# A change to a kernel

A Trainium2 kernel in Tile. Each change is traced through the code before it is run; then its result is given, and at the end why.

## The inputs

From the reference program:

~~~python
D_MODEL = 1024
BATCH = 1
SEQ = 256
DEPTH = 1
NSA_HEADS = 8
NSA_GROUPS = 2
NSA_HPG = NSA_HEADS // NSA_GROUPS
HEAD_DIM = 64
NSA_DIM = NSA_HEADS * HEAD_DIM
NSA_KV_DIM = NSA_GROUPS * HEAD_DIM
CMP_BLOCK = 32
CMP_STRIDE = 16
CMP_HIDDEN = 256
SEL_BLOCK = 64
SEL_TOPN = 16
WINDOW = 512
Q_BLOCK = 128
SEL_Q_BLOCK = 32
FORCE_BONUS = 1.0e4
ATTN_SCALE = HEAD_DIM ** -0.5
RWKV_HEADS = 8
RWKV_HEAD_DIM = 64
RWKV_DIM = RWKV_HEADS * RWKV_HEAD_DIM
LORA_W = 64
LORA_A = 64
LORA_G = 128
RWKV_GN_EPS = 64e-5
N_BUCKETS = 32
MAX_DISTANCE = 128
PEER_HEADS = 8
N_KEYS = 128
N_EXPERTS = N_KEYS * N_KEYS
PEER_KEY_DIM = 128
PEER_HALF = PEER_KEY_DIM // 2
PEER_TOPK = 16
PEER_TOKEN_BLOCK = 128
ALPHA = (2.0 * DEPTH) ** 0.25
BETA = (8.0 * DEPTH) ** -0.25
LN_EPS = 1e-5
NEG = -1e30
RWKV_COLS = 3 * RWKV_DIM + LORA_W + LORA_A + LORA_G
IN_SIZES = (NSA_DIM,) + (NSA_KV_DIM,) * 6 + (3 * NSA_HEADS, RWKV_COLS, 2 * D_MODEL)
D_IN = int(sum(IN_SIZES))
~~~

The reference program's inputs, by name, type and shape:

~~~text
x: float32 [1, 256, 1024]
ln_in_g: float32 [1024]
ln_in_b: float32 [1024]
rel_bias: float32 [32, 8]
w_in: float32 [1, 1024, 5144]
token_mu: float32 [1, 1792]
cmp_pos: float32 [1, 2, 32, 64]
cmp_w1: float32 [1, 2, 2048, 256]
cmp_b1: float32 [1, 2, 256]
cmp_w2: float32 [1, 2, 256, 64]
cmp_b2: float32 [1, 2, 64]
rwkv_w0: float32 [1, 512]
rwkv_w2: float32 [1, 64, 512]
rwkv_a0: float32 [1, 512]
rwkv_a2: float32 [1, 64, 512]
rwkv_g2: float32 [1, 128, 512]
rwkv_k_k: float32 [1, 512]
rwkv_k_a: float32 [1, 512]
rwkv_r_k: float32 [1, 8, 64]
rwkv_lnx_g: float32 [1, 512]
rwkv_lnx_b: float32 [1, 512]
w_o_nsa: float32 [1, 512, 1024]
w_o_rwkv: float32 [1, 512, 1024]
w_out: float32 [1, 1024, 1024]
ln_mix_g: float32 [1, 1024]
ln_mix_b: float32 [1, 1024]
peer_w_query: float32 [1, 1024, 1024]
peer_sub_keys: float32 [1, 8, 2, 128, 64]
peer_u: float32 [1, 16384, 1024]
peer_v: float32 [1, 16384, 1024]
ln_ffn_g: float32 [1, 1024]
ln_ffn_b: float32 [1, 1024]
~~~

## The kernel

This version passes the check below. Parts that the changes do not touch are left out, as marked.

~~~python
import math
from contextlib import ExitStack
import numpy as np
import concourse.bass as bass
import concourse.tile as tile
from concourse import mybir
from concourse._compat import with_exitstack
F32 = mybir.dt.float32
F32R = mybir.dt.float32r
I32 = mybir.dt.int32
U32 = mybir.dt.uint32
AF = mybir.ActivationFunctionType
OP = mybir.AluOpType
AX = mybir.AxisListType
S, D, P = 256, 1024, 128
NT = S // P
KD = D // P
NP = 4
D_IN = 5144
ALPHA = 2.0 ** 0.25
LN_EPS = 1e-5
GN_EPS = 64e-5
NEG = -1e30
DEC = -math.exp(-0.5)
GC0 = 0.044715
GC1 = math.sqrt(2.0 / math.pi)
LEVELS = 7
NG, NT2 = 7, 4
SIDE0, SIDE1 = 24, 2
C_LO, C_G, C_K, C_R, C_V, C_KC, C_VC, C_Q, C_KS, C_KW, C_MG = 0, 1, 2, 6, 10, 14, 15, 16, 20, 21, 22
N_CH = 38
PRM = ["w0", "a0", "k_k", "k_a", "lnx_g", "lnx_b", "r_k"]
CA = [("ident", 128), ("prm", 44), ("lnT", 32)]
CBK = [("bones", 128), ("lora", 512), ("g2", 512), ("lvl", LEVELS * 128), ("scan1", NP * 129)]
CCK = [("flip", 128), ("cm31", 1), ("gsel", 8), ("pos", 32), ("cw2", 256), ("rbd", 32), ("CB", 256)]
CD = [("sk", 1024), ("iota", 16)]
PACKS = [("ca", CA), ("cb", CBK), ("cc", CCK), ("cd", CD)]
def _tables():
    c = {}
    c["ident"] = np.eye(P, dtype=np.float32)
    c["flip"] = c["ident"][::-1]
    c["bones"] = np.kron(np.eye(2), np.ones((64, 64))).astype(np.float32)
    i = np.arange(P)
    lv = np.zeros((P, LEVELS, P), np.float32)
    for l in range(LEVELS):
        b = i >> l
        lv[:, l, :] = ((b[:, None] >> 1) == (b[None, :] >> 1)) & (b[:, None] == b[None, :] + 1)
    c["lvl"] = lv.reshape(P, -1)
    s1 = np.ones((P, NP, 129), np.float32)
    s1[:, :, 0] = 0.0
    c["scan1"] = s1.reshape(P, -1)
    c["cm31"] = (i >= 31).astype(np.float32)[:, None]
    c["gsel"] = (i[:, None] // 16 == np.arange(8)[None, :]).astype(np.float32)
    c["iota"] = np.tile(np.arange(16, dtype=np.float32), (P, 1))
    return c
def _buckets(d):
    d = np.maximum(d, 0)
    large = 16 + (np.log(np.maximum(d, 1).astype(np.float32) / np.float32(16))
                  / np.float32(math.log(128 / 16)) * np.float32(16)).astype(np.int32)
    return np.where(d < 16, d, np.minimum(large, 31))
def layout(inp):
    a = {k: np.asarray(v) for k, v in inp.items()}
    f = np.ascontiguousarray
    o = {}
# ... lines 65 to 80 left out
    cb = np.concatenate([np.arange(896, 1024), np.arange(1152, 1280)])
# ... lines 82 to 102 left out
    rbd = np.zeros((4, 32, 4, 8), np.float32)
# ... lines 104 to 114 left out
                          a["ln_ffn_g"][0], a["ln_ffn_b"][0]], 0))
    s_, t_ = np.arange(P)[:, None], np.arange(P)[None, :]
    am = np.stack([s_ < t_, s_ <= t_], 1)
    o["amask"] = f(am.astype(np.int32))
    u = np.arange(512)
    d = 384 - u - 1
    oh = (np.arange(32)[:, None] == _buckets(d)[None, :]) & (d >= 0)[None, :]
    o["oh1"] = oh.astype(np.float32)
    o["neg1"] = np.tile(np.where(d >= 0, 0.0, NEG).astype(np.float32), (8, 1))
    n = np.arange(16)
# ... lines 125 to 127 left out
    oc = (np.arange(32)[:, None, None] == _buckets(dd)[None]) & ok[None]
    o["oh2"] = f(oc.astype(np.float32).reshape(32, NT, P, 4, 4).transpose(4, 0, 1, 3, 2).reshape(P, NT, 4, P))
    ng = np.where(ok, 0.0, NEG).astype(np.float32).reshape(NT, P, 1, 16).transpose(1, 0, 2, 3)
    c["CB"] = np.broadcast_to(ng, (P, NT, 8, 16)).reshape(P, 256)
    for name, items in PACKS:
        o[name] = f(np.concatenate([c[k] for k, _ in items], 1))
    return o
@with_exitstack
def body(ctx: ExitStack, tc: tile.TileContext, I: dict, out: bass.AP, dbg=None, mark=lambda n: None):
    nc = tc.nc
    V, A, G, T, SY = nc.vector, nc.scalar, nc.gpsimd, nc.tensor, nc.sync
    cp = ctx.enter_context(tc.tile_pool(name="const", bufs=1))
    sb = ctx.enter_context(tc.tile_pool(name="sb", bufs=1))
    bk = ctx.enter_context(tc.tile_pool(name="blk", bufs=1))
    ps = ctx.enter_context(tc.tile_pool(name="psum", bufs=1, space=bass.MemoryType.PSUM))
    dr = ctx.enter_context(tc.tile_pool(name="dram", bufs=1, space=bass.MemoryType.DRAM))
    PSB = {"A": 2, "B": 3, "C": 2, "D": 1}
    def psum(shape, name, tag="C"):
        return ps.tile(shape, F32, name=name, tag=tag, bufs=PSB[tag])
    def gblk(shape, name, dt=F32):
        return bk.tile(shape, dt, name=name, tag="g", bufs=NG)
    def tmp(shape, name, bufs=2):
        return sb.tile(shape, F32, name=name, tag="t_" + name, bufs=bufs)
    def bcast(ap, shape):
        return ap.to_broadcast(shape)
    def t2(shape, name, dt=F32):
        return sb.tile(shape, dt, name=name, tag="t2", bufs=NT2)
    def rt(shape, name):
        return sb.tile(shape, F32, name=name, tag="r_" + name)
    xs = []
    for ti in range(NT):
        x = sb.tile([P, D], F32, name="x", tag="t4", bufs=2)
        (SY, A)[ti].dma_start(x, I["x"][ti * P:(ti + 1) * P, :])
        xs.append(x)
    cs = {}
    def load_pack(name):
        items = dict(PACKS)[name]
        t = cp.tile([P, sum(n for _, n in items)], F32, name=name)
        SY.dma_start(t, I[name])
        off = 0
        for n, w in items:
            cs[n] = t[:, off:off + w]
            off += w
    load_pack("ca")
    ident = cs["ident"]
    prm = cs["prm"]
    mu = prm[:, 0:14]
    pr = {n: prm[:, 14 + 4 * i:18 + 4 * i] for i, n in enumerate(PRM)}
    b2k = prm[:, 42:43]
    lnT = cs["lnT"].rearrange("p (a k) -> p a k", a=4)
    def ln_params(i):
        t = gblk([P, 2, D], "lnp")
        SY.dma_start(t, bass.AP(tensor=I["ln"].tensor, offset=I["ln"].offset + 2 * i * D,
                                ap=[[0, P], [D, 2], [1, D]]))
        return t
# ... lines 183 to 185 left out
        V.tensor_scalar(x, v, eps, None, op0=OP.add)
        oi = o.bitcast(I32)
        V.tensor_scalar(oi, x.bitcast(I32), 1, None, op0=OP.logical_shift_right)
        V.tensor_scalar(oi, oi, -1.0, float(0x5F3759DF), op0=OP.mult, op1=OP.add)
        for _ in range(3):
# ... lines 191 to 197 left out
    def ln_stats(xin, mv):
        st = tmp([P, 2, 6], "lnst")
        xv = xin.rearrange("p (c f) -> p c f", c=2)
        for c in range(2):
            V.bn_stats(st[:, c, :], xv[:, c, :])
        V.bn_aggr(mv, st)
    def layer_norm(xin, o):
        mv = tmp([P, 2], "lnmv")
        ln_stats(xin, mv)
        rs = tmp([P, 1], "lnrs")
        rsqrt_small(rs, mv[:, 1:2], LN_EPS)
        V.tensor_scalar(o, xin, mv[:, 0:1], rs, op0=OP.subtract, op1=OP.mult)
    def copy(i, o, s):
        A.activation(o, s, AF.Copy)
    def transpose_to(dst, src, n, name, tag="C"):
        for k0 in range(0, n, 4):
            m = min(4, n - k0)
            p = psum([P, 4, P], name, tag)
            for k in range(m):
                T.transpose(p[:, k, :], src(k0 + k), ident)
            copy(k0 // 4, dst[:, k0:k0 + m, :], p[:, :m, :])
    def ln_transpose(xn, dst, li):
        for k0 in range(0, KD, 4):
            p = psum([P, 4, P], "pt")
            for k in range(4):
                T.transpose(p[:, k, :], xn[:, (k0 + k) * P:(k0 + k + 1) * P], ident)
            for k in range(4):
                A.activation(dst[:, k0 + k, :], p[:, k, :], AF.Identity, scale=lnT[:, li, k0 + k:k0 + k + 1],
                             bias=lnT[:, li + 1, k0 + k:k0 + k + 1])
    mark('ln_in')
    hs = []
    hd_ = dr.tile([NT, P, D], F32, name="hd")
# ... lines 230 to 232 left out
    for ti in range(NT):
# ... lines 234 to 236 left out
    for ti in range(NT):
        h = sb.tile([P, D], F32, name=f"h{ti}", tag=f"h{ti}")
        V.tensor_scalar(h, xs[ti], mv0[:, ti, 0:1], rs0[:, ti:ti + 1], op0=OP.subtract, op1=OP.mult)
        hs.append(h)
    for ti in range(NT):
        h32 = sb.tile([P, KD, P], F32, name="h32", tag="t4", bufs=2)
        ln_transpose(hs[ti], h32, 0)
        sl = slice(ti * P, (ti + 1) * P)
# ... lines 245 to 248 left out
    def split(hl, w, eng):
        A.activation(hl[0], w, AF.Copy)
        eng.tensor_tensor(hl[1], w, hl[0].bitcast(F32), op=OP.subtract)
    def proj_chunk(p, w, eng):
        hl = gblk([P, 2, KD, P], "hl", F32R)
        split((hl[:, 0], hl[:, 1]), w, eng)
        for k in range(KD):
            T.matmul(p, hl[:, 0, k, :], hTh[:, k, :], start=k == 0, stop=False)
            T.matmul(p, hl[:, 0, k, :], hTl[:, k, :], start=False, stop=False)
            T.matmul(p, hl[:, 1, k, :], hTh[:, k, :], start=False, stop=k == KD - 1)
    def proj_pair(j, eng):
        wa = gblk([P, 2, KD, P], "wa")
        SY.dma_start(wa, I["wa"][j])
        p = psum([P, 2, S], "pp", "A")
        for c in range(2):
            proj_chunk(p[:, c, :], wa[:, c], eng)
        return p
    mark('proj_rw')
    LOG = sb.tile([P, 2, S], F32, name="LOG", tag="LOG")
    KRV = [[sb.tile([P, 4, P], F32, name=f"{n}{ti}", tag=f"{n}{ti}") for n in ("KT", "RT", "VT")]
           for ti in range(NT)]
    for j in range(7):
        p = proj_pair(j, V)
        if j == 1:
            load_pack("cb")
            bones, lora, g2 = cs["bones"], cs["lora"], cs["g2"]
            amask = cp.tile([P, 2, P], I32, name="amask")
            SY.dma_start(amask, I["amask"])
        if j == 3:
            lnp = ln_params(0)
            for ti in range(NT):
                G.tensor_mul(hs[ti], hs[ti], lnp[:, 0, :])
                G.tensor_add(hs[ti], hs[ti], lnp[:, 1, :])
                SY.dma_start(hd_[ti], hs[ti])
        z = sb.tile([P, 2, S + 1], F32, name="z", tag=f"r_Tm{j % 2}")
        V.memset(z[:, :, 0:1], 0.0)
        A.activation(z[:, :, 1:], p, AF.Copy)
        d = sb.tile([P, 2, S], F32, name="zd", tag=f"r_Mm{j % 2}")
        G.tensor_sub(d, z[:, :, 0:S], z[:, :, 1:])
        for c in range(2):
# ... lines 289 to 291 left out
            else:
                for ti in range(NT):
                    o = KRV[ti][(j - 1) // 2][:, 2 * ((j - 1) % 2) + c, :]
                    V.scalar_tensor_tensor(o, d[:, c, ti * P:(ti + 1) * P], m, z[:, c, 1 + ti * P:1 + (ti + 1) * P],
                                           op0=OP.mult, op1=OP.add)
    if dbg:
        dbg("LOG", LOG)
    ASB = [cp.tile([P, 4, 2, 2, P], F32, name=f"ASB{g}") for g in range(2)]
    for g in range(2):
        G.memset(ASB[g].rearrange("p a b c d -> p (a b c d)"), 0.0)
    hp0 = cp.tile([P, 8], F32, name="hp0")
    V.tensor_scalar(hp0[:, 0:4], pr["w0"], 0.5, None, op0=OP.mult)
    V.tensor_scalar(hp0[:, 4:8], pr["a0"], 0.5, None, op0=OP.mult)
    def c4(ap, n=P):
        return bcast(ap[:, :, None], [P, 4, n])
    def rwkv(ti, st_prev):
        sl = slice(ti * P, (ti + 1) * P)
        K, R, Vt = KRV[ti]
        lo = tmp([P, P], "lo", 1)
        A.activation(lo[0:64], LOG[0:64, 0, sl], AF.Tanh)
        A.activation(lo[64:128], LOG[64:128, 0, sl], AF.Copy)
        pw = psum([P, 4, P], "pw", "B")
        pa = psum([P, 4, P], "pa", "B")
        for c in range(4):
            T.matmul(pw[:, c, :], lora[0:64, c * P:(c + 1) * P], lo[0:64], start=True, stop=True)
            T.matmul(pa[:, c, :], lora[64:128, c * P:(c + 1) * P], lo[64:128], start=True, stop=True)
        ld = rt([P, 4, 129], "ld")
        V.memset(ld[:, :, 0:1], 0.0)
        aa = rt([P, 4, P], "aa")
        for c in range(4):
            A.activation(ld[:, c, 1:], pw[:, c, :], AF.Tanh, bias=hp0[:, c:c + 1], scale=0.5)
            A.activation(aa[:, c, :], pa[:, c, :], AF.Tanh, bias=hp0[:, 4 + c:5 + c], scale=0.5)
        V.tensor_scalar(ld[:, :, 1:], ld[:, :, 1:], 0.5 * DEC, 0.5 * DEC, op0=OP.mult, op1=OP.add)
        V.tensor_scalar(aa, aa, 0.5, 0.5, op0=OP.mult, op1=OP.add)
        L = rt([P, 4, 129], "L")
        V.tensor_tensor_scan(L.rearrange("p a b -> p (a b)"), cs["scan1"], ld.rearrange("p a b -> p (a b)"), 0.0,
                             op0=OP.mult, op1=OP.add)
        Lm = tmp([P, 4, 1], "Lm", 1)
        V.tensor_copy(Lm, L[:, :, 64:65])
        eLm = tmp([P, 4, 1], "eLm", 2)
        A.activation(eLm, Lm, AF.Exp)
        V.tensor_sub(L, L, bcast(Lm, [P, 4, 129]))
        Ep = rt([P, 4, 129], "Ep")
        A.activation(Ep, L, AF.Exp)
        En = ld
        A.activation(En, L, AF.Exp, scale=-1.0)
        kx = rt([P, 4, P], "kx")
        V.tensor_mul(kx, K, c4(pr["k_k"]))
        sq = sb.tile([P, 4, P], F32, name="sq", tag="r_Usb")
# ... lines 341 to 345 left out
        V.reciprocal(sq, sq)
        V.tensor_mul(kx, kx, sq)
        k2 = rt([P, 4, P], "k2")
        V.scalar_tensor_tensor(k2, aa, -1.0, c4(pr["k_a"]), op0=OP.add, op1=OP.mult)
        V.scalar_tensor_tensor(k2, k2, 1.0, K, op0=OP.add, op1=OP.mult)
        AR = sb.tile([P, 4, 2, P], F32, name="AR", tag="ab", bufs=2)
        V.scalar_tensor_tensor(AR[:, :, 0, :], kx, -1.0, Ep[:, :, 0:P], op0=OP.mult, op1=OP.mult)
        V.tensor_mul(AR[:, :, 1, :], R, Ep[:, :, 1:])
        BK = sb.tile([P, 2, 4, P], F32, name="BK", tag="ab", bufs=2)
        V.tensor_mul(aa, kx, aa)
        V.tensor_mul(BK[:, 0], aa, En[:, :, 1:])
        V.tensor_mul(BK[:, 1], k2, En[:, :, 1:])
        V.tensor_mul(k2, k2, R)
        V.tensor_mul(k2, k2, c4(pr["r_k"]))
        pbn = psum([P, 4, P], "pn", "B")
        T.matmul(pbn.rearrange("p a b -> p (a b)"), bones, k2.rearrange("p a b -> p (a b)"), start=True, stop=True)
        bon = L[:, :, 0:P]
        V.tensor_mul(bon, pbn, Vt)
        gs = tmp([P, P], "gs", 1)
        A.activation(gs, LOG[:, 1, sl], AF.Tanh, scale=0.5)
        V.tensor_scalar(gs, gs, 0.5, 0.5, op0=OP.mult, op1=OP.add)
        Vn = sb.tile([P, 4, P], F32, name="Vn", tag="r_aa")
        transpose_to(Vn, lambda c: Vt[:, c, :], 4, "pt", "B")
        if dbg and ti == 0:
            dbg("kk", kx); dbg("Ep", Ep); dbg("AR", AR); dbg("BK", BK); dbg("bon", bon)
        if ti:
            V.tensor_mul(st_prev, st_prev, bcast(eLm, [P, 4, 64]))
        Usb = rt([P, 8, 64], "Usb")
        y = kx
        for g in range(2):
            heads = [(2 * g + i // 2, i % 2) for i in range(4)]
            As = ASB[g]
            for i, (c, b) in enumerate(heads):
                r = slice(64 * b, 64 * b + 64)
                pA = psum([P, 2, 2, P], "pA", "B")
                for q in range(2):
                    T.matmul(pA[:, q].rearrange("p a b -> p (a b)"), BK[r, q, c, :],
                             AR[r, c].rearrange("p a b -> p (a b)"), start=True, stop=True)
                V.copy_predicated(As[:, i], bcast(amask[:, None], [P, 2, 2, P]), pA)
            Tm = rt([P, 4, P], f"Tm{g}")
            Mm = rt([P, 4, P], f"Mm{g}")
            Z = rt([P, 4, P], f"Z{g}")
            idb = bcast(ident[:, None, :], [P, 4, P])
            def lvl(l):
                return bcast(cs["lvl"][:, None, l * P:(l + 1) * P], [P, 4, P])
            pz = psum([P, 4, P], "pz", "B")
            for i in range(4):
# ... lines 393 to 399 left out
            for l in range(1, LEVELS):
# ... lines 401 to 410 left out
                for i in range(4):
                    T.matmul(pm[:, i, :], Z[:, i, :], Mm[:, i, :], start=True, stop=True)
                V.tensor_add(Mm, pm, Mm)
                yield None, None
            W = rt([P, 4, 64], "W")
            for b in range(2):
                pW = psum([P, 2, 64], "pW", "B")
                r = slice(64 * b, 64 * b + 64)
                for q in range(2):
                    c = 2 * g + q
                    T.matmul(pW[:, q, :], As[:, 2 * q + b, 1, 0, :], Vn[:, c, r], start=True, stop=ti == 0)
                    if ti:
                        T.matmul(pW[:, q, :], AR[r, c, 0, :], st_prev[r, c, :], start=False, stop=True)
                copy(g, W[:, b:4:2, :], pW)
            pU = psum([P, 4, 64], "pW", "B")
            for i in range(4):
                T.matmul(pU[:, i, :], Mm[:, i, :], W[:, i, :], start=True, stop=True)
            copy(g + 1, Usb[:, 4 * g:4 * g + 4, :], pU)
            pY = psum([P, 2, P], "pY", "B")
            for i, (c, b) in enumerate(heads):
                r = slice(64 * b, 64 * b + 64)
                T.matmul(pY[r, c - 2 * g, :], Usb[:, 4 * g + i, :], As[:, i, 0, 1, :], start=True, stop=False)
                T.matmul(pY[r, c - 2 * g, :], Vn[:, c, r], As[:, i, 1, 1, :], start=False, stop=ti == 0)
                if ti:
                    T.matmul(pY[r, c - 2 * g, :], st_prev[r, c, :], AR[r, c, 1, :], start=False, stop=True)
            A.activation(y[:, 2 * g:2 * g + 2, :], pY, AF.Copy)
        st = None
        if ti == 0:
            BKn = [sb.tile([P, 4, P], F32, name=f"BKn{q}", tag=f"r_Tm{q}") for q in range(2)]
            for q in range(2):
                transpose_to(BKn[q], lambda c: BK[:, q, c, :], 4, "pt", "B")
            pS = psum([P, 4, 64], "pW", "B")
            for c in range(4):
                for b in range(2):
                    r = slice(64 * b, 64 * b + 64)
                    T.matmul(pS[r, c, :], BKn[0][:, c, r], Usb[:, 2 * c + b, :], start=True, stop=False)
                    T.matmul(pS[r, c, :], BKn[1][:, c, r], Vn[:, c, r], start=False, stop=True)
            st = cp.tile([P, 4, 64], F32, name="state")
            V.tensor_mul(st, pS, bcast(Ep[:, :, 128:129], [P, 4, 64]))
        sq = ld[:, :, 0:P]
        f2 = lambda t: t.rearrange("p a b -> p (a b)")
        pm1 = psum([P, 4, P], "pn", "B")
        T.matmul(f2(pm1), bones, f2(y), start=True, stop=True)
        V.scalar_tensor_tensor(y, pm1, -1.0 / 64, y, op0=OP.mult, op1=OP.add)
        V.tensor_mul(sq, y, y)
        pv1 = psum([P, 4, P], "pn", "B")
        T.matmul(pv1, bones, sq, start=True, stop=True)
# ... lines 458 to 469 left out
        V.tensor_mul(yr, y, pg)
        yield yr, st
    mark('rwkv0')
    for yr0, st in rwkv(0, None):
        pass
    mark('bias')
    load_pack("cc")
    oh1 = t2([32, 512], "oh1")
    SY.dma_start(oh1, I["oh1"])
    rb = cp.tile([32, 8], F32, name="rb")
    SY.dma_start(rb, I["rel_bias"])
    neg1 = t2([8, 512], "neg1")
    SY.dma_start(neg1, I["neg1"])
    oh2 = sb.tile([P, NT, 4, P], F32, name="oh2", tag="t4", bufs=2)
    SY.dma_start(oh2, I["oh2"])
    CB = cs["CB"].rearrange("p (t h n) -> p t h n", t=NT, h=8)
    rbd, pos = cs["rbd"], cs["pos"].rearrange("p (a b) -> p a b", a=2)
    cw2 = cs["cw2"].rearrange("p (a b c) -> p a b c", a=2, b=2)
    cb1 = t2([32, 512], "cb1")
    SY.dma_start(cb1, bass.AP(tensor=I["cb1"].tensor, offset=I["cb1"].offset, ap=[[0, 32], [1, 512]]))
    cb2 = cp.tile([P, 64], F32, name="cb2")
    SY.dma_start(cb2, bass.AP(tensor=I["cb2"].tensor, offset=I["cb2"].offset, ap=[[0, P], [1, 64]]))
    pb = psum([8, 512], "pb")
    T.matmul(pb, rb, oh1, start=True, stop=True)
    ext = t2([8, 512], "ext")
    V.tensor_add(ext, pb, neg1)
    extd = dr.tile([8, 512], F32, name="extd")
    G.dma_start(extd, ext)
    BH = cp.tile([P, 8, 256], F32, name="BH")
    for q in range(4):
        hk = t2([P, 2, 256], "hk")
        G.dma_start(hk, bass.AP(tensor=extd.tensor, offset=extd.offset + 128 + 1024 * q,
                                ap=[[1, P], [512, 2], [1, 256]]))
# ... lines 503 to 505 left out
    for ti in range(NT):
# ... lines 507 to 511 left out
    def plain_pair(j, name, short=False):
        p = proj_pair(j, G)
        t = t2([P, 2, S], name) if short else sb.tile([P, 2, S], F32, name=name, tag=name)
        copy(j, t, p)
        return t
    mark('proj_nsa')
    CC = plain_pair(C_KC // 2, "CC", True)
    QT = [plain_pair(C_Q // 2 + i, f"QT{i}") for i in range(2)]
    KK = plain_pair(C_KS // 2, "KK")
    wb = gblk([P, 2, KD, P], "wb")
    SY.dma_start(wb, I["wb"])
    wbs = [gblk([P, 2, KD, P], f"wb{q}", F32R) for q in range(2)]
    split(wbs, wb, G)
    VN = sb.tile([P, NT, 256], F32, name="VN", tag="VN")
    for ti in range(NT):
        p = psum([P, 2, P], "pp", "A")
        sl = slice(ti * P, (ti + 1) * P)
# ... lines 529 to 537 left out
    GTt = sb.tile([24, S], F32, name="GTt", tag="GTt")
    copy(0, GTt, p[0:24, :])
    load_pack("cd")
    sk = cs["sk"].rearrange("p (a b) -> p a b", a=8)
    mark('cmp')
    cw1 = []
    for i in range(4):
        t = gblk([P, 8, 256], "cw1")
        SY.dma_start(t, I["cw1"][i].rearrange("p (j n) -> p j n", n=256))
        cw1.append(t)
    p1 = psum([32, 512], "pc1")
    for kv in range(2):
        X = t2([P, 16, 2, 16], "X")
        for g in range(2):
            ks = t2([P, 272], "ks")
            V.memset(ks[:, 240:272], 0.0)
            G.dma_start(ks[0:64, 0:256], CC[64 * g:64 * g + 64, kv, :])
            G.dma_start(ks[64:128, 0:255], CC[64 * g:64 * g + 64, kv, 1:256])
            kap = ks[:]
            src = bass.AP(tensor=kap.tensor, offset=kap.offset, ap=[list(kap.ap[0]), [2, 8], [16, 16]])
            V.tensor_add(X[:, 0:8, g, :], src, bcast(pos[:, kv, 0:8, None], [P, 8, 16]))
            src = bass.AP(tensor=kap.tensor, offset=kap.offset + 16, ap=[list(kap.ap[0]), [2, 8], [16, 16]])
            V.tensor_add(X[:, 8:16, g, :], src, bcast(pos[:, kv, 8:16, None], [P, 8, 16]))
        for jj in range(16):
            T.matmul(p1[:, kv * 256:kv * 256 + 256], X[:, jj].rearrange("p g n -> p (g n)"),
                     cw1[2 * kv + jj // 8][:, jj % 8, :], start=jj == 0, stop=jj == 15)
    u = t2([32, 512], "cu")
    V.tensor_add(u, p1, cb1)
    u2 = t2([32, 512], "cu2")
    V.tensor_mul(u2, u, u)
    V.tensor_scalar(u2, u2, GC0, 1.0, op0=OP.mult, op1=OP.add)
    V.tensor_mul(u2, u2, u)
    A.activation(u2, u2, AF.Tanh, scale=GC1)
    V.scalar_tensor_tensor(u, u2, 1.0, u, op0=OP.add, op1=OP.mult)
    pT = psum([P, 4, 32], "pc2")
    for i in range(4):
        T.transpose(pT[:, i, :], u[:, i * P:(i + 1) * P], ident[0:32, 0:32])
    HT = cp.tile([P, 4, 32], F32, name="HT")
    V.tensor_copy(HT, pT)
    pk = psum([P, 32], "pc3")
    w2d = t2([P, 2, 2, 64], "w2d")
    V.tensor_copy(w2d, bcast(cw2[:, 0, :, None, :], [P, 2, 2, 64]))
    for m in range(2):
        T.matmul(pk, w2d[:, m].rearrange("p a b -> p (a b)"), HT[:, m, :], start=m == 0, stop=m == 1)
    kcT = cp.tile([P, 16], F32, name="kcT")
    for g in range(2):
        V.tensor_scalar(kcT[64 * g:64 * g + 64, :], pk[64 * g:64 * g + 64, 16 * g:16 * g + 16], 0.5,
                        b2k[64 * g:64 * g + 64, :], op0=OP.mult, op1=OP.add)
    HV = t2([P, 2, 4, 32], "HV")
    V.tensor_copy(HV, bcast(HT[:, 2:4, None, :], [P, 2, 4, 32]))
    pv = psum([P, 64], "pc4")
    for m in range(2):
        T.matmul(pv, HV[:, m].rearrange("p a b -> p (a b)"), cw2[:, 1, m, :], start=m == 0, stop=m == 1)
    vt = tmp([P, 64], "vt", 1)
    V.scalar_tensor_tensor(vt, pv, 0.5, cb2, op0=OP.mult, op1=OP.add)
    VC = cp.tile([P, 4, 2, 64], F32, name="VC")
    for g in range(8):
        V.tensor_scalar(VC[:, g // 2, g % 2, :], vt, cs["gsel"][:, g:g + 1], None, op0=OP.mult)
    if dbg:
        dbg("kcT", kcT); dbg("VC", VC)
    def nsa(ti):
        sl = slice(ti * P, (ti + 1) * P)
        ns = P * (ti + 1)
        gt = tmp([P, 8, 3], "gt", 1)
        pg = psum([P, 24], "pt")
        T.transpose(pg, GTt[:, sl], ident[0:24, 0:24])
        A.activation(gt.rearrange("p a b -> p (a b)"), pg, AF.Tanh, scale=0.5)
        V.tensor_scalar(gt, gt, 0.5, 0.5, op0=OP.mult, op1=OP.add)
        lc = tmp([P, 8, 16], "lc", 1)
        for b in range(2):
            pL = psum([P, 4, 16], "pL")
            r = slice(64 * b, 64 * b + 64)
            for i in range(4):
                T.matmul(pL[:, i, :], QT[i // 2][r, i % 2, sl], kcT[r, :], start=True, stop=True)
            V.scalar_tensor_tensor(lc[:, 4 * b:4 * b + 4], pL, 0.125, CB[:, ti, 4 * b:4 * b + 4], op0=OP.mult, op1=OP.add)
        cmx = tmp([P, 8], "cmx", 1)
        V.tensor_reduce(cmx, lc, axis=AX.X, op=OP.max)
        V.tensor_sub(lc, lc, bcast(cmx[:, :, None], [P, 8, 16]))
        A.activation(lc, lc, AF.Exp)
        V.tensor_reduce(cmx, lc, axis=AX.X, op=OP.add)
        V.reciprocal(cmx, cmx)
        V.tensor_mul(cmx, cmx, gt[:, :, 0])
        if ti == 0:
            V.tensor_scalar(cmx, cmx, cs["cm31"], None, op0=OP.mult)
# ... lines 622 to 626 left out
        PcT = tmp([P, P], "PcT", 1)
        A.activation(PcT, pct, AF.Copy)
        pO = psum([P, 4, P], "pO", "D")
        for i in range(4):
            T.matmul(pO[:, i, :], VC[:, i].rearrange("p g d -> p (g d)"), PcT, start=True, stop=False)
            for b in range(2):
                h = 4 * b + i
                r = slice(64 * b, 64 * b + 64)
                pq = psum([P, 2, 256], "pq")
                for w in range(2):
                    T.matmul(pq[:, w, 0:ns], QT[i // 2][r, i % 2, sl], KK[r, w, 0:ns], start=True, stop=True)
                s_ = t2([P, 2, 256], "s")
                V.scalar_tensor_tensor(s_[:, :, 0:ns], pq[:, :, 0:ns], 0.125,
                                       bcast(BH[:, h:h + 1, 256 - ns:256], [P, 2, ns]), op0=OP.mult, op1=OP.add)
                sm = tmp([P, 3, 2], "sm", 4)
                V.tensor_reduce(sm[:, 0], s_[:, :, 0:ns], axis=AX.X, op=OP.max, negate=True)
                for w in range(2):
                    A.activation(s_[:, w, 0:ns], s_[:, w, 0:ns], AF.Exp, bias=sm[:, 0, w:w + 1],
                                 accum_out=sm[:, 1, w:w + 1])
                V.reciprocal(sm[:, 2], sm[:, 1])
# ... lines 647 to 663 left out
    TG = [[sb.tile([P, 8, P], F32, name=f"TG{ti}{q}", tag=f"h{q}" if ti == 0 else f"TG1{q}") for q in range(2)]
          for ti in range(NT)]
    def gates():
        mark('gates')
        for j in range(8):
            p = proj_pair(C_MG // 2 + j, G)
            for ti in range(NT):
                A.activation(TG[ti][j // 4][:, 2 * (j % 4):2 * (j % 4) + 2, :], p[:, :, ti * P:(ti + 1) * P], AF.Tanh, scale=0.5)
    def merge(ti, yn, yr):
        sl = slice(ti * P, (ti + 1) * P)
# ... lines 674 to 678 left out
        mT = sb.tile([P, 8, P], F32, name="mT", tag="t4", bufs=2)
# ... lines 680 to 698 left out
        h = sb.tile([P, D], F32, name=f"h{ti}", tag=f"h{ti}")
        SY.dma_start(h, hd_[ti])
        A.activation(h, h, AF.Copy, scale=ALPHA)
# ... lines 702 to 709 left out
        xT = sb.tile([P, 8, P], F32, name="x2T", tag="t4", bufs=2)
# ... lines 711 to 714 left out
    def retrieve(ti, xT):
        GATE = tmp([P, 8, 16], "GATE", 2)
        IDU = sb.tile([P, 8, 16], U32, name="IDU", tag="IDU", bufs=2)
# ... lines 718 to 722 left out
        for hd in range(8):
# ... lines 724 to 735 left out
            tix = sb.tile([P, 2, 16], U32, name="tix", tag="tix", bufs=2)
# ... lines 737 to 739 left out
                V.match_replace(sc[:, p_, :], tv[:, p_, 0:8], sc[:, p_, :], -3e38)
                V.max(tv[:, p_, 8:16], sc[:, p_, :])
                V.max_index(tix[:, p_, 8:16], tv[:, p_, 8:16], sc[:, p_, :])
            cand = tmp([P, 16, 16], "cand", 2)
            V.tensor_add(cand, bcast(tv[:, 0, :, None], [P, 16, 16]), bcast(tv[:, 1, None, :], [P, 16, 16]))
            cf = cand.rearrange("p a b -> p (a b)")
            top = tmp([P, 16], "top", 2)
            ps_ = sb.tile([P, 2, 16], U32, name="posn", tag="posn", bufs=2)
# ... lines 748 to 753 left out
            V.tensor_scalar(ps_[:, 0, :], ps_[:, 0, :], 4, None, op0=OP.logical_shift_right)
            pf = tmp([P, 2, 16], "pf", 2)
            V.tensor_copy(pf, ps_)
            tf = tmp([P, 2, 16], "tf", 2)
            V.tensor_copy(tf, tix)
            V.tensor_scalar(tf[:, 0, :], tf[:, 0, :], 128.0, None, op0=OP.mult)
            eq = tmp([P, 2, 16, 16], "eq", 1)
            for q in range(2):
                V.tensor_tensor(eq[:, q], bcast(pf[:, q, :, None], [P, 16, 16]),
                                bcast(cs["iota"][:, None, :], [P, 16, 16]), op=OP.is_equal)
                V.tensor_mul(eq[:, q], eq[:, q], bcast(tf[:, q, None, :], [P, 16, 16]))
            pf2 = tmp([P, 2, 16], "pf2", 2)
            V.tensor_reduce(pf2, eq, axis=AX.X, op=OP.add)
            V.tensor_add(IDU[:, hd, :], pf2[:, 0, :], pf2[:, 1, :])
            nm = tmp([P, 3], "nm", 2)
            V.tensor_scalar(nm[:, 0:1], top[:, 0:1], -1.0, None, op0=OP.mult)
            A.activation(top, top, AF.Exp, bias=nm[:, 0:1], accum_out=nm[:, 1:2])
            V.reciprocal(nm[:, 2:3], nm[:, 1:2])
            V.tensor_scalar(GATE[:, hd, :], top, nm[:, 2:3], 0.5, op0=OP.mult, op1=OP.mult)
# ... lines 773 to 791 left out
        for _ in experts(ti, x2, acc, *prev):
# ... lines 793 to 813 left out
    def finish(ti, x2, acc):
        lp = ln_params(2)
        o = sb.tile([P, D], F32, name="o", tag="t4", bufs=2)
        for n in range(2):
            V.scalar_tensor_tensor(o[:, n * 512:(n + 1) * 512], x2[:, n * 512:(n + 1) * 512], ALPHA, acc[n],
                                   op0=OP.mult, op1=OP.add)
        layer_norm(o, o)
        V.tensor_mul(o, o, lp[:, 0, :])
        V.tensor_add(o, o, lp[:, 1, :])
        SY.dma_start(out[ti * P:(ti + 1) * P, :], o)
# ... lines 824 to 843 left out
    for _ in mix(0):
# ... lines 845 to 852 left out
    for n, _ in enumerate(peer(0, acc0, *xa)):
# ... lines 854 to 856 left out
    for _ in side:
# ... lines 858 to 862 left out
    for _ in res["main1"]:
# ... lines 864 to 866 left out
def kernel(**inputs):
# ... lines 868 to 872 left out
    for n, a in arrs.items():
        aps[n] = nc.dram_tensor(f"in_{n}_dram", a.shape, mybir.dt.from_np(a.dtype), kind="ExternalInput").ap()
        feeds[f"in_{n}_dram"] = np.ascontiguousarray(a)
    o = nc.dram_tensor("out_0_dram", (S, D), F32, kind="ExternalOutput").ap()
# ... lines 877 to 881 left out
~~~

## The check

Each version is built for the chip and then run in the instruction-level simulator with its race detector on. The run must end, and the outputs must be finite and agree with the reference within bounds. A version can fail by a data race, a semaphore race, a deadlock, NaN or inf, wrong values, a read of memory that it has not written, or a refusal by the build. The simulator fills memory that was never written with NaN and refuses most reads of bytes that still belong to an earlier tile. Tile gives a tile its slot at its first write; tiles of one tag take their slots in the order in which the code first writes them, while other ready work may be reordered; a deadlock over slots is found when the kernel is built.

## Change 1, to the kernel above

~~~diff
--- before.py
+++ after.py
@@ -1,5 +1,6 @@
 import math
 from contextlib import ExitStack
+import ml_dtypes
 import numpy as np
 import concourse.bass as bass
 import concourse.tile as tile
@@ -7,7 +8,9 @@
 from concourse._compat import with_exitstack
 F32 = mybir.dt.float32
 F32R = mybir.dt.float32r
+BF16 = mybir.dt.bfloat16
 I32 = mybir.dt.int32
+U8 = mybir.dt.uint8
 U32 = mybir.dt.uint32
 AF = mybir.ActivationFunctionType
 OP = mybir.AluOpType
@@ -31,10 +34,12 @@
 N_CH = 38
 PRM = ["w0", "a0", "k_k", "k_a", "lnx_g", "lnx_b", "r_k"]
 CA = [("ident", 128), ("prm", 44), ("lnT", 32)]
-CBK = [("bones", 128), ("lora", 512), ("g2", 512), ("lvl", LEVELS * 128), ("scan1", NP * 129)]
-CCK = [("flip", 128), ("cm31", 1), ("gsel", 8), ("pos", 32), ("cw2", 256), ("rbd", 32), ("CB", 256)]
+CBK = [("bones", 128), ("lora", 512), ("g2", 512)]
+CBF = [("lvl", LEVELS * 128), ("scan1", NP * 129)]
+CC0 = [("flip", 128), ("pos", 32), ("cw2", 256), ("rbd", 32), ("sum4", 32)]
+CCK = [("cm31", 1), ("gsel", 8), ("CB", 256)]
 CD = [("sk", 1024), ("iota", 16)]
-PACKS = [("ca", CA), ("cb", CBK), ("cc", CCK), ("cd", CD)]
+PACKS = [("ca", CA), ("cb", CBK), ("cbf", CBF), ("cc0", CC0), ("cc", CCK), ("cd", CD)]
 def _tables():
     c = {}
     c["ident"] = np.eye(P, dtype=np.float32)
@@ -51,6 +56,7 @@
     c["scan1"] = s1.reshape(P, -1)
     c["cm31"] = (i >= 31).astype(np.float32)[:, None]
     c["gsel"] = (i[:, None] // 16 == np.arange(8)[None, :]).astype(np.float32)
+    c["sum4"] = np.tile(np.eye(32, dtype=np.float32), (4, 1))
     c["iota"] = np.tile(np.arange(16, dtype=np.float32), (P, 1))
     return c
 def _buckets(d):
@@ -115,7 +121,7 @@
                           a["ln_ffn_g"][0], a["ln_ffn_b"][0]], 0))
     s_, t_ = np.arange(P)[:, None], np.arange(P)[None, :]
     am = np.stack([s_ < t_, s_ <= t_], 1)
-    o["amask"] = f(am.astype(np.int32))
+    o["amask"] = f(am.astype(np.uint8))
     u = np.arange(512)
     d = 384 - u - 1
     oh = (np.arange(32)[:, None] == _buckets(d)[None, :]) & (d >= 0)[None, :]
@@ -131,6 +137,7 @@
     c["CB"] = np.broadcast_to(ng, (P, NT, 8, 16)).reshape(P, 256)
     for name, items in PACKS:
         o[name] = f(np.concatenate([c[k] for k, _ in items], 1))
+    o["cbf"] = o["cbf"].astype(ml_dtypes.bfloat16)
     return o
 @with_exitstack
 def body(ctx: ExitStack, tc: tile.TileContext, I: dict, out: bass.AP, dbg=None, mark=lambda n: None):
@@ -162,7 +169,8 @@
     cs = {}
     def load_pack(name):
         items = dict(PACKS)[name]
-        t = cp.tile([P, sum(n for _, n in items)], F32, name=name)
+        w = sum(n for _, n in items)
+        t = t2([P, w], name) if name == "cc0" else cp.tile([P, w], BF16 if name == "cbf" else F32, name=name)
         SY.dma_start(t, I[name])
         off = 0
         for n, w in items:
@@ -271,8 +279,9 @@
         p = proj_pair(j, V)
         if j == 1:
             load_pack("cb")
+            load_pack("cbf")
             bones, lora, g2 = cs["bones"], cs["lora"], cs["g2"]
-            amask = cp.tile([P, 2, P], I32, name="amask")
+            amask = cp.tile([P, 2, P], U8, name="amask")
             SY.dma_start(amask, I["amask"])
         if j == 3:
             lnp = ln_params(0)
@@ -299,6 +308,9 @@
     ASB = [cp.tile([P, 4, 2, 2, P], F32, name=f"ASB{g}") for g in range(2)]
     for g in range(2):
         G.memset(ASB[g].rearrange("p a b c d -> p (a b c d)"), 0.0)
+    ARZ = cp.tile([P, 2, 4, 2, P], F32, name="ARZ")
+    for b in range(2):
+        G.memset(ARZ[64 - 64 * b:128 - 64 * b, b].rearrange("p a b c -> p (a b c)"), 0.0)
     hp0 = cp.tile([P, 8], F32, name="hp0")
     V.tensor_scalar(hp0[:, 0:4], pr["w0"], 0.5, None, op0=OP.mult)
     V.tensor_scalar(hp0[:, 4:8], pr["a0"], 0.5, None, op0=OP.mult)
@@ -307,20 +319,23 @@
     def rwkv(ti, st_prev):
         sl = slice(ti * P, (ti + 1) * P)
         K, R, Vt = KRV[ti]
-        lo = tmp([P, P], "lo", 1)
-        A.activation(lo[0:64], LOG[0:64, 0, sl], AF.Tanh)
-        A.activation(lo[64:128], LOG[64:128, 0, sl], AF.Copy)
-        pw = psum([P, 4, P], "pw", "B")
-        pa = psum([P, 4, P], "pa", "B")
+        lo = tmp([P, 2, P], "lo", 1)
+        G.memset(lo[64:128, 0, :], 0.0)
+        G.memset(lo[0:64, 1, :], 0.0)
+        A.activation(lo[0:64, 0, :], LOG[0:64, 0, sl], AF.Tanh)
+        A.activation(lo[64:128, 1, :], LOG[64:128, 0, sl], AF.Copy)
+        pwa = []
         for c in range(4):
-            T.matmul(pw[:, c, :], lora[0:64, c * P:(c + 1) * P], lo[0:64], start=True, stop=True)
-            T.matmul(pa[:, c, :], lora[64:128, c * P:(c + 1) * P], lo[64:128], start=True, stop=True)
+            if c % 2 == 0:
+                pwa.append(psum([P, 2, 2, P], "pw", "B"))
+            T.matmul(pwa[-1][:, c % 2].rearrange("p a b -> p (a b)"), lora[:, c * P:(c + 1) * P],
+                     lo.rearrange("p a b -> p (a b)"), start=True, stop=True)
         ld = rt([P, 4, 129], "ld")
         V.memset(ld[:, :, 0:1], 0.0)
         aa = rt([P, 4, P], "aa")
         for c in range(4):
-            A.activation(ld[:, c, 1:], pw[:, c, :], AF.Tanh, bias=hp0[:, c:c + 1], scale=0.5)
-            A.activation(aa[:, c, :], pa[:, c, :], AF.Tanh, bias=hp0[:, 4 + c:5 + c], scale=0.5)
+            A.activation(ld[:, c, 1:], pwa[c // 2][:, c % 2, 0, :], AF.Tanh, bias=hp0[:, c:c + 1], scale=0.5)
+            A.activation(aa[:, c, :], pwa[c // 2][:, c % 2, 1, :], AF.Tanh, bias=hp0[:, 4 + c:5 + c], scale=0.5)
         V.tensor_scalar(ld[:, :, 1:], ld[:, :, 1:], 0.5 * DEC, 0.5 * DEC, op0=OP.mult, op1=OP.add)
         V.tensor_scalar(aa, aa, 0.5, 0.5, op0=OP.mult, op1=OP.add)
         L = rt([P, 4, 129], "L")
@@ -348,10 +363,11 @@
         k2 = rt([P, 4, P], "k2")
         V.scalar_tensor_tensor(k2, aa, -1.0, c4(pr["k_a"]), op0=OP.add, op1=OP.mult)
         V.scalar_tensor_tensor(k2, k2, 1.0, K, op0=OP.add, op1=OP.mult)
-        AR = sb.tile([P, 4, 2, P], F32, name="AR", tag="ab", bufs=2)
-        V.scalar_tensor_tensor(AR[:, :, 0, :], kx, -1.0, Ep[:, :, 0:P], op0=OP.mult, op1=OP.mult)
-        V.tensor_mul(AR[:, :, 1, :], R, Ep[:, :, 1:])
-        BK = sb.tile([P, 2, 4, P], F32, name="BK", tag="ab", bufs=2)
+        for b in range(2):
+            r = slice(64 * b, 64 * b + 64)
+            V.scalar_tensor_tensor(ARZ[r, b, :, 0, :], kx[r], -1.0, Ep[r, :, 0:P], op0=OP.mult, op1=OP.mult)
+            V.tensor_mul(ARZ[r, b, :, 1, :], R[r], Ep[r, :, 1:])
+        BK = sb.tile([P, 2, 4, P], F32, name="BK", tag="bk")
         V.tensor_mul(aa, kx, aa)
         V.tensor_mul(BK[:, 0], aa, En[:, :, 1:])
         V.tensor_mul(BK[:, 1], k2, En[:, :, 1:])
@@ -367,20 +383,19 @@
         Vn = sb.tile([P, 4, P], F32, name="Vn", tag="r_aa")
         transpose_to(Vn, lambda c: Vt[:, c, :], 4, "pt", "B")
         if dbg and ti == 0:
-            dbg("kk", kx); dbg("Ep", Ep); dbg("AR", AR); dbg("BK", BK); dbg("bon", bon)
+            dbg("kk", kx); dbg("Ep", Ep); dbg("BK", BK); dbg("bon", bon)
         if ti:
-            V.tensor_mul(st_prev, st_prev, bcast(eLm, [P, 4, 64]))
+            V.tensor_mul(st_prev, st_prev, bcast(eLm, [P, 4, P]))
         Usb = rt([P, 8, 64], "Usb")
         y = kx
         for g in range(2):
             heads = [(2 * g + i // 2, i % 2) for i in range(4)]
             As = ASB[g]
             for i, (c, b) in enumerate(heads):
-                r = slice(64 * b, 64 * b + 64)
                 pA = psum([P, 2, 2, P], "pA", "B")
                 for q in range(2):
-                    T.matmul(pA[:, q].rearrange("p a b -> p (a b)"), BK[r, q, c, :],
-                             AR[r, c].rearrange("p a b -> p (a b)"), start=True, stop=True)
+                    T.matmul(pA[:, q].rearrange("p a b -> p (a b)"), BK[:, q, c, :],
+                             ARZ[:, b, c].rearrange("p a b -> p (a b)"), start=True, stop=True)
                 V.copy_predicated(As[:, i], bcast(amask[:, None], [P, 2, 2, P]), pA)
             Tm = rt([P, 4, P], f"Tm{g}")
             Mm = rt([P, 4, P], f"Mm{g}")
@@ -413,40 +428,39 @@
                 V.tensor_add(Mm, pm, Mm)
                 yield None, None
             W = rt([P, 4, 64], "W")
+            pW = psum([P, 4, P], "pW", "B")
+            for i, (c, b) in enumerate(heads):
+                T.matmul(pW[:, i, :], As[:, i, 1, 0, :], Vn[:, c, :], start=True, stop=ti == 0)
+                if ti:
+                    T.matmul(pW[:, i, :], ARZ[:, b, c, 0, :], st_prev[:, c, :], start=False, stop=True)
             for b in range(2):
-                pW = psum([P, 2, 64], "pW", "B")
-                r = slice(64 * b, 64 * b + 64)
-                for q in range(2):
-                    c = 2 * g + q
-                    T.matmul(pW[:, q, :], As[:, 2 * q + b, 1, 0, :], Vn[:, c, r], start=True, stop=ti == 0)
-                    if ti:
-                        T.matmul(pW[:, q, :], AR[r, c, 0, :], st_prev[r, c, :], start=False, stop=True)
-                copy(g, W[:, b:4:2, :], pW)
-            pU = psum([P, 4, 64], "pW", "B")
+                copy(g, W[:, b:4:2, :], pW[:, b:4:2, 64 * b:64 * b + 64])
+            pU = psum([P, 4, P], "pW", "B")
             for i in range(4):
-                T.matmul(pU[:, i, :], Mm[:, i, :], W[:, i, :], start=True, stop=True)
-            copy(g + 1, Usb[:, 4 * g:4 * g + 4, :], pU)
+                T.matmul(pU[:, i, :], Mm[:, i, :], W[:, i - i % 2:i - i % 2 + 2, :].rearrange("p a b -> p (a b)"),
+                         start=True, stop=True)
+            for b in range(2):
+                copy(g, Usb[:, 4 * g + b:4 * g + 4:2, :], pU[:, b:4:2, 64 * b:64 * b + 64])
             pY = psum([P, 2, P], "pY", "B")
             for i, (c, b) in enumerate(heads):
                 r = slice(64 * b, 64 * b + 64)
                 T.matmul(pY[r, c - 2 * g, :], Usb[:, 4 * g + i, :], As[:, i, 0, 1, :], start=True, stop=False)
                 T.matmul(pY[r, c - 2 * g, :], Vn[:, c, r], As[:, i, 1, 1, :], start=False, stop=ti == 0)
                 if ti:
-                    T.matmul(pY[r, c - 2 * g, :], st_prev[r, c, :], AR[r, c, 1, :], start=False, stop=True)
+                    T.matmul(pY[r, c - 2 * g, :], st_prev[:, c, r], ARZ[:, b, c, 1, :], start=False, stop=True)
             A.activation(y[:, 2 * g:2 * g + 2, :], pY, AF.Copy)
         st = None
         if ti == 0:
             BKn = [sb.tile([P, 4, P], F32, name=f"BKn{q}", tag=f"r_Tm{q}") for q in range(2)]
             for q in range(2):
                 transpose_to(BKn[q], lambda c: BK[:, q, c, :], 4, "pt", "B")
-            pS = psum([P, 4, 64], "pW", "B")
+            pS = psum([P, 4, P], "pW", "B")
             for c in range(4):
-                for b in range(2):
-                    r = slice(64 * b, 64 * b + 64)
-                    T.matmul(pS[r, c, :], BKn[0][:, c, r], Usb[:, 2 * c + b, :], start=True, stop=False)
-                    T.matmul(pS[r, c, :], BKn[1][:, c, r], Vn[:, c, r], start=False, stop=True)
-            st = cp.tile([P, 4, 64], F32, name="state")
-            V.tensor_mul(st, pS, bcast(Ep[:, :, 128:129], [P, 4, 64]))
+                T.matmul(pS[:, c, :], BKn[0][:, c, :], Usb[:, 2 * c:2 * c + 2, :].rearrange("p a b -> p (a b)"),
+                         start=True, stop=False)
+                T.matmul(pS[:, c, :], BKn[1][:, c, :], Vn[:, c, :], start=False, stop=True)
+            st = cp.tile([P, 4, P], F32, name="state")
+            V.tensor_mul(st, pS, bcast(Ep[:, :, 128:129], [P, 4, P]))
         sq = ld[:, :, 0:P]
         f2 = lambda t: t.rearrange("p a b -> p (a b)")
         pm1 = psum([P, 4, P], "pn", "B")
@@ -473,6 +487,7 @@
     for yr0, st in rwkv(0, None):
         pass
     mark('bias')
+    load_pack("cc0")
     load_pack("cc")
     oh1 = t2([32, 512], "oh1")
     SY.dma_start(oh1, I["oh1"])
@@ -517,7 +532,11 @@
     mark('proj_nsa')
     CC = plain_pair(C_KC // 2, "CC", True)
     QT = [plain_pair(C_Q // 2 + i, f"QT{i}") for i in range(2)]
-    KK = plain_pair(C_KS // 2, "KK")
+    KK = sb.tile([P, 2, 2, S], F32, name="KK", tag="KK")
+    pk = proj_pair(C_KS // 2, G)
+    for b in range(2):
+        G.memset(KK[64 - 64 * b:128 - 64 * b, b].rearrange("p a b -> p (a b)"), 0.0)
+        copy(0, KK[64 * b:64 * b + 64, b], pk[64 * b:64 * b + 64])
     wb = gblk([P, 2, KD, P], "wb")
     SY.dma_start(wb, I["wb"])
     wbs = [gblk([P, 2, KD, P], f"wb{q}", F32R) for q in range(2)]
@@ -545,7 +564,7 @@
         t = gblk([P, 8, 256], "cw1")
         SY.dma_start(t, I["cw1"][i].rearrange("p (j n) -> p j n", n=256))
         cw1.append(t)
-    p1 = psum([32, 512], "pc1")
+    p4 = psum([P, 512], "pc1")
     for kv in range(2):
         X = t2([P, 16, 2, 16], "X")
         for g in range(2):
@@ -559,8 +578,13 @@
             src = bass.AP(tensor=kap.tensor, offset=kap.offset + 16, ap=[list(kap.ap[0]), [2, 8], [16, 16]])
             V.tensor_add(X[:, 8:16, g, :], src, bcast(pos[:, kv, 8:16, None], [P, 8, 16]))
         for jj in range(16):
-            T.matmul(p1[:, kv * 256:kv * 256 + 256], X[:, jj].rearrange("p g n -> p (g n)"),
-                     cw1[2 * kv + jj // 8][:, jj % 8, :], start=jj == 0, stop=jj == 15)
+            q = jj % 4
+            T.matmul(p4[32 * q:32 * q + 32, kv * 256:kv * 256 + 256], X[:, jj].rearrange("p g n -> p (g n)"),
+                     cw1[2 * kv + jj // 8][:, jj % 8, :], start=jj < 4, stop=jj >= 12, tile_position=(0, 32 * q))
+    s4 = t2([P, 512], "s4")
+    copy(0, s4, p4)
+    p1 = psum([32, 512], "pc1")
+    T.matmul(p1, cs["sum4"], s4, start=True, stop=True)
     u = t2([32, 512], "cu")
     V.tensor_add(u, p1, cb1)
     u2 = t2([32, 512], "cu2")
@@ -572,16 +596,17 @@
     pT = psum([P, 4, 32], "pc2")
     for i in range(4):
         T.transpose(pT[:, i, :], u[:, i * P:(i + 1) * P], ident[0:32, 0:32])
-    HT = cp.tile([P, 4, 32], F32, name="HT")
+    HT = t2([P, 4, 32], "HT")
     V.tensor_copy(HT, pT)
     pk = psum([P, 32], "pc3")
     w2d = t2([P, 2, 2, 64], "w2d")
     V.tensor_copy(w2d, bcast(cw2[:, 0, :, None, :], [P, 2, 2, 64]))
     for m in range(2):
         T.matmul(pk, w2d[:, m].rearrange("p a b -> p (a b)"), HT[:, m, :], start=m == 0, stop=m == 1)
-    kcT = cp.tile([P, 16], F32, name="kcT")
+    kcT = cp.tile([P, 2, 16], F32, name="kcT")
+    G.memset(kcT.rearrange("p a b -> p (a b)"), 0.0)
     for g in range(2):
-        V.tensor_scalar(kcT[64 * g:64 * g + 64, :], pk[64 * g:64 * g + 64, 16 * g:16 * g + 16], 0.5,
+        V.tensor_scalar(kcT[64 * g:64 * g + 64, g, :], pk[64 * g:64 * g + 64, 16 * g:16 * g + 16], 0.5,
                         b2k[64 * g:64 * g + 64, :], op0=OP.mult, op1=OP.add)
     HV = t2([P, 2, 4, 32], "HV")
     V.tensor_copy(HV, bcast(HT[:, 2:4, None, :], [P, 2, 4, 32]))
@@ -604,12 +629,13 @@
         A.activation(gt.rearrange("p a b -> p (a b)"), pg, AF.Tanh, scale=0.5)
         V.tensor_scalar(gt, gt, 0.5, 0.5, op0=OP.mult, op1=OP.add)
         lc = tmp([P, 8, 16], "lc", 1)
+        pL = psum([P, 4, 2, 16], "pL")
+        for i in range(4):
+            T.matmul(pL[:, i].rearrange("p b n -> p (b n)"), QT[i // 2][:, i % 2, sl],
+                     kcT.rearrange("p b n -> p (b n)"), start=True, stop=True)
         for b in range(2):
-            pL = psum([P, 4, 16], "pL")
-            r = slice(64 * b, 64 * b + 64)
-            for i in range(4):
-                T.matmul(pL[:, i, :], QT[i // 2][r, i % 2, sl], kcT[r, :], start=True, stop=True)
-            V.scalar_tensor_tensor(lc[:, 4 * b:4 * b + 4], pL, 0.125, CB[:, ti, 4 * b:4 * b + 4], op0=OP.mult, op1=OP.add)
+            V.scalar_tensor_tensor(lc[:, 4 * b:4 * b + 4], pL[:, :, b, :], 0.125, CB[:, ti, 4 * b:4 * b + 4],
+                                   op0=OP.mult, op1=OP.add)
         cmx = tmp([P, 8], "cmx", 1)
         V.tensor_reduce(cmx, lc, axis=AX.X, op=OP.max)
         V.tensor_sub(lc, lc, bcast(cmx[:, :, None], [P, 8, 16]))
@@ -632,9 +658,8 @@
             for b in range(2):
                 h = 4 * b + i
                 r = slice(64 * b, 64 * b + 64)
-                pq = psum([P, 2, 256], "pq")
-                for w in range(2):
-                    T.matmul(pq[:, w, 0:ns], QT[i // 2][r, i % 2, sl], KK[r, w, 0:ns], start=True, stop=True)
+                pq = psum([P, 2, ns], "pq")
+                T.matmul(pq[:, :, 0:ns], QT[i // 2][:, i % 2, sl], KK[:, b, :, 0:ns], start=True, stop=True)
                 s_ = t2([P, 2, 256], "s")
                 V.scalar_tensor_tensor(s_[:, :, 0:ns], pq[:, :, 0:ns], 0.125,
                                        bcast(BH[:, h:h + 1, 256 - ns:256], [P, 2, ns]), op0=OP.mult, op1=OP.add)
@@ -740,7 +765,7 @@
                 V.match_replace(sc[:, p_, :], tv[:, p_, 0:8], sc[:, p_, :], -3e38)
                 V.max(tv[:, p_, 8:16], sc[:, p_, :])
                 V.max_index(tix[:, p_, 8:16], tv[:, p_, 8:16], sc[:, p_, :])
-            cand = tmp([P, 16, 16], "cand", 2)
+            cand = tmp([P, 16, 16], "cand", 1)
             V.tensor_add(cand, bcast(tv[:, 0, :, None], [P, 16, 16]), bcast(tv[:, 1, None, :], [P, 16, 16]))
             cf = cand.rearrange("p a b -> p (a b)")
             top = tmp([P, 16], "top", 2)
@@ -757,13 +782,13 @@
             tf = tmp([P, 2, 16], "tf", 2)
             V.tensor_copy(tf, tix)
             V.tensor_scalar(tf[:, 0, :], tf[:, 0, :], 128.0, None, op0=OP.mult)
-            eq = tmp([P, 2, 16, 16], "eq", 1)
+            pf2 = tmp([P, 2, 16], "pf2", 2)
             for q in range(2):
-                V.tensor_tensor(eq[:, q], bcast(pf[:, q, :, None], [P, 16, 16]),
+                eq = tmp([P, 16, 16], "eq", 1)
+                V.tensor_tensor(eq, bcast(pf[:, q, :, None], [P, 16, 16]),
                                 bcast(cs["iota"][:, None, :], [P, 16, 16]), op=OP.is_equal)
-                V.tensor_mul(eq[:, q], eq[:, q], bcast(tf[:, q, None, :], [P, 16, 16]))
-            pf2 = tmp([P, 2, 16], "pf2", 2)
-            V.tensor_reduce(pf2, eq, axis=AX.X, op=OP.add)
+                V.tensor_mul(eq, eq, bcast(tf[:, q, None, :], [P, 16, 16]))
+                V.tensor_reduce(pf2[:, q, :], eq, axis=AX.X, op=OP.add)
             V.tensor_add(IDU[:, hd, :], pf2[:, 0, :], pf2[:, 1, :])
             nm = tmp([P, 3], "nm", 2)
             V.tensor_scalar(nm[:, 0:1], top[:, 0:1], -1.0, None, op0=OP.mult)
~~~

### Trace

1. Hunks in order.
- Imports, `BF16`, `U8`; packs split: `cb` loses `lvl`/`scan1` to the bf16 pack `cbf`; `cc` loses `flip`, `pos`, `cw2`, `rbd` to `cc0`, which gains `sum4`.
- `amask` becomes uint8.
- `load_pack`: `cc0` is now a `t2` tile (tag "t2", `NT2` slots); the others stay in `cp`.
- `ARZ` [P,2,4,2,P], zeroed in the other head's half; `AR` goes; `BK` moves from tag "ab" (2 slots) to "bk" (1).
- `lo` becomes [P,2,P] with zero halves; `pw`/`pa` become two `pwa` banks.
- `pA`, `pW`, `pU`, `pY`, `pS` and state: K=128 operands, state [P,4,P].
- `KK` [P,2,2,S] with zero halves.
- `p4` in four column tiles, `s4` (t2), `p1` by a `sum4` matmul.
- `HT` moves to t2; `kcT` [P,2,16]; `pL` and `pq` merged.
- `cand` to one buffer; `eq` split per q.

2. Packs. Is every name in some loaded pack before use? `lvl` and `scan1` come with `load_pack("cbf")` at j == 1, before `rwkv`. `o["cbf"]` is cast to bf16 on the host, so the plain SY DMA has equal dtypes and needs no cast. The constants are 0 and 1, exact in bf16. `cc0` is 128+32+256+32+32 = 480 columns, within a t2 slot of 512 floats. `amask` is uint8 on both sides. Closed by those widths and dtypes.

3. `ARZ`. Who writes the bytes that a full-partition matmul reads? For b=0, `ARZ[64 - 64 * b:128 - 64 * b, b]` zeroes rows 64–127 and the per-call `ARZ[r, b, ...]` fills 0–63; for b=1 the opposite. All 128 rows are written. Closed.

4. `lo`: `G.memset(lo[64:128, 0, :], 0.0)` and `G.memset(lo[0:64, 1, :], 0.0)` with the two activations cover it. `pwa` gets c=0,1 in the first bank and c=2,3 in the second: 2·2·128 floats = one 2 KiB bank, two tiles of tag B with 3 slots. The reads use `pwa[c // 2][:, c % 2, 0, :]`, the slice written for that c.

5. `pW`, full bank [P,4,P]. Does a start of slice i+1 break the sum of slice i? The Trainium skill (PSUM page) says a starting matmul clears the written bits of the bank, not data. For ti=1 the order is start i, accumulate i, then start i+1; slice i is already complete. The wanted block is `pW[:, b:4:2, 64 * b:64 * b + 64]`, columns of head b. The state's off-diagonal blocks are finite; in `pW` the zero rows of `ARZ[:, b, c, 0, :]` cancel those of the other head. `st_prev[:, c, r]` against `ARZ[:, b, c, 1, :]` has the same cancellation. `pU` over the pair i−i%2 gives Mm_i times both W's; column block 64b selects i. `pS` diagonal blocks are the old ones. Values hold.

6. `KK`: for each b the memset takes the other 64 partitions, the copy its own, so both halves are written. `pq` [P,2,ns] with ns=256 is 512 floats, one bank. `kcT` is memset whole and then filled per g; `pL` column order is b, n, read as `pL[:, :, b, :]`. Consistent.

7. `p4`. jj=0..3 start quadrants q=0..3, jj=12..15 stop them. For kv=1 the start clears a quadrant whose kv=0 columns are already finished. The groups lie in different 32-partition quadrants of one bank, which the same page calls independent. All 128 rows are written before `copy(0, s4, p4)`, and `sum4` adds rows q·32+m. Closed.

8. SBUF growth per partition: ARZ +8192, tag "ab" to "bk" −4096, `amask` −768, `cbf` −2824, `KK` +2048, state +1024, packs `cc` −1792, `lo` +512, `cand` −1024, `eq` −1024, `HT` −512, `kcT` +64. The sum is −200 bytes; space is no issue.

9. Tag "t2". `NG, NT2 = 7, 4` is not altered, so four slots. Who holds one, and until when?
- `cc0`: written by `load_pack("cc0")` at 'bias'; last printed read is `cw2[:, 1, m, :]` in the `pv` matmuls.
- `cb1`: written by its DMA in 'bias'; read in `V.tensor_add(u, p1, cb1)`, after both kv trips.
- `CC`: `plain_pair(C_KC // 2, "CC", True)`, short, hence t2; read by the `ks` DMAs up to kv=1, g=1.
- `oh1`, `neg1`, `ext`, `hk`: readers come before 'cmp', or lie in lines left out there; they can be freed.

10. First trip of 'cmp', kv=0, g=0. `X = t2(...)` only names X; its slot is taken at its first write. First comes `V.memset(ks[:, 240:272], 0.0)`: `ks` takes a slot. Live: `cc0`, `cb1`, `CC`, `ks` = 4 of 4. Next is `V.tensor_add(X[:, 0:8, g, :], src, bcast(pos[:, kv, 0:8, None], ...))`, X's first write, which needs a fifth.
Can any of the four be free? `ks` is an input of that very add. `pos` is a slice of `cc0`, also an input of it, and `sum4` and `cw2` come later still. `CC` is needed by `ks` for g=1 and kv=1; those ks tiles are first written after X in tag order. `cb1` waits for `u`, which needs `p1`, then `s4`, `p4` and the matmuls over X. Each holder waits, directly or through a chain, on X's write, and X waits on a holder.

11. Could scheduling avoid it? Tiles of one tag are first written in code order, and `cc0`, `cb1`, `CC`, `ks`, X is that order; the releases depend on all accessors. Reordering of other work frees nothing. In the version before, `cc` was in `cp`, so `cb1`, `CC`, `ks`, X made exactly four, and the next `ks` reused the earlier one's slot; the added holder makes five. The later trips, `s4` and `HT` are never reached.

12. Remaining: `eq` per q with one buffer is written, multiplied and reduced before q=1's write; `cand` with one buffer serialises heads. Its unprinted readers in `retrieve` are not guessed at.

13. Weighing: arithmetic, coverage of zeros, PSUM groups and space close. The slot cycle in tag "t2" is met on every schedule and when the kernel is built, before any value exists. The forecast is a deadlock over slots at the first write of X.

Verdict before the run: it deadlocks (chance of passing: 4 in 100).

### Result

The version deadlocked.

~~~text
DeadlockException: Deadlock detected!
Tile X_1477 (needed by I-1482, InstTensorTensor from kernel.py::577) is waiting for a slot of tag 't2' of pool 'sb' (bufs=4); all of that tag's slots are held by CC_1193, cb1_1093, cc0_1081, ks_1478.
Tile k2_3000 (needed by I-3001, InstTensorScalarPtr from kernel.py::364) is waiting for a slot of tag 'r_k2' of pool 'sb' (bufs=1); all of that tag's slots are held by k2_690.
Tile hl_1772 (needed by I-1773, InstActivation from kernel.py::258) is waiting for a slot of tag 'g' of pool 'blk' (bufs=7); all of that tag's slots are held by cw1_1468, cw1_1470, cw1_1472, cw1_1474, hTh_76, hTl_77, wa_1769.
If the tiles on a line above must be live at the same time, raise bufs= for their tag or give some of them another tag.
  line 902, in kernel: with tile.TileContext(nc) as tc:
~~~

## Trying a fix

Step 10 found it: X_1477, first written by I-1482, needs a fifth 't2' slot while CC_1193, cb1_1093, cc0_1081 and ks_1478 hold bufs=4. Moving `cc0` into the tag of `BK`, idle between the two `rwkv` calls, restores four holders and adds no bytes.

~~~diff
--- before.py
+++ after.py
@@ -171,5 +171,8 @@
         items = dict(PACKS)[name]
         w = sum(n for _, n in items)
-        t = t2([P, w], name) if name == "cc0" else cp.tile([P, w], BF16 if name == "cbf" else F32, name=name)
+        if name == "cc0":
+            t = sb.tile([P, w], F32, name=name, tag="bk")
+        else:
+            t = cp.tile([P, w], BF16 if name == "cbf" else F32, name=name)
         SY.dma_start(t, I[name])
         off = 0
~~~

At X's first write the holders become `cb1`, `CC`, `ks` and X, which fit four slots; later `ks` tiles, `s4` and `HT` find released ones. `cc0` takes 1920 of the 4096 bytes of tag "bk" after the first `BK`; the second `BK` waits for its readers, likely all traced by the end of 'cmp'. Space does not grow, unlike with `NT2` of 5. Left-out readers, the column tiles and the new dtypes, never yet simulated, are the remaining risk. Chance of passing: 82 in 100.

The patched version passed the check.

The pass confirms that four "t2" slots suffice once `cc0` leaves the tag, and the check finds no later fault; the patched version was not run on a chip. The patch cures the fault. The shared slot also orders work: the load of `cc0` waits for the last use of the first `BK`, and the second `BK` waits for the readers of `cc0`. "Idle between the two `rwkv` calls" rested partly on left-out lines, since only `rwkv(0, None)` is printed.

## Why change 1 failed

By the stated check, a tile gets its slot at its first write, and tiles of one tag are first written in code order. A slot must therefore be free before a tile's first write, even when that write itself reads other holders of the tag. Before the change `cc` had its own place in `cp`, outside the shared tag, so `cb1`, `CC`, `ks` and X filled the four slots exactly. The change put `cc0`, which holds `pos`, `sum4` and `cw2`, in that tag as a fifth tile that must be live there. The message's lines on `k2` and `hl` are not separate faults: the patch changes neither of their tags, and it passes.

On a chip. The build stops while the instructions are being ordered, so no program exists and nothing reaches a chip.

The trace in hindsight. The forecast was right, for the real cause. Steps 10 and 11 decided it and hold. The space sum of step 8 recounts to −200 bytes, and step 2's width of `cc0` to 480 columns. Step 9's claim that `oh1`, `neg1`, `ext` and `hk` can be freed rested partly on left-out lines; the message settles it, since none of them is a holder. Step 12 left the readers of `cand` open; the patched version keeps that part and passes. No second fault showed.

To carry over. When a change moves a long-lived tile into a shared tag, count, at the first write of each later tile, the holders of that tag that cannot be released before it, including that write's own inputs and any tile loaded early but read late. That count and the new tile together must not exceed the tag's bufs.
